# A change to a kernel

A Trainium2 kernel in raw Bass. Each change is traced through the code before it is run; then its result is given, and at the end why.

## The inputs

From the reference program:

~~~python
D_MODEL = 1024
BATCH = 1
SEQ = 256
DEPTH = 2
N_MIXERS = 2
N_GLA_LAYERS = (DEPTH + 1) // 2
N_SB_LAYERS = DEPTH // 2
D_FF = 2816
EPS = 1e-6
GLA_HEADS = 4
GLA_DK = D_MODEL // 2
GLA_DV = D_MODEL
GLA_HK = GLA_DK // GLA_HEADS
GLA_HV = GLA_DV // GLA_HEADS
GLA_GATE_RANK = 16
GLA_GATE_TAU = 16.0
GLA_CHUNK = 64
GLA_IN_COLS = GLA_DK + GLA_DK + GLA_DV + GLA_DV + GLA_GATE_RANK
SB_HEADS = 16
SB_HD = D_MODEL // SB_HEADS
SB_QBLOCK = 128
SB_IN_COLS = 3 * D_MODEL
DEPTH_2 = 1
N_META = 16
NORM_EPS = 1e-6
SSM_WIDTH = D_MODEL // 2
SSM_GROUP = 16
SSM_GROUPS = SSM_WIDTH // SSM_GROUP
SSM_STATE = 64
ML_WIDTH = D_MODEL
ML_HEADS = 4
ML_HEAD_DIM = ML_WIDTH // ML_HEADS
ML_CHUNK = 64
ML_CONV = 4
ML_QKV_BLOCK = 4
PEER_HEADS = 8
PEER_NKEYS = 128
PEER_EXPERTS = PEER_NKEYS * PEER_NKEYS
PEER_TOPK = 16
PEER_QDIM = 256
PEER_HALF = PEER_QDIM // 2
PEER_TOKEN_BLOCK = 256
IN_COLS = SSM_WIDTH + 2 * ML_WIDTH + 2 * D_MODEL
_drawn_inputs = setup_inputs
def setup_inputs(seed=0):
    out = dict(first_inputs(seed))
    for name, value in second_inputs(seed + 1).items():
        if name != "x":
            out[name + "_2"] = value
    return out
def setup_inputs(seed=0):
    import zlib
    import numpy as np
    out = dict(_drawn_inputs(seed))
    spreads = {}
    factors = {'ffn2_norm': 3.636,
     'gla_o_norm': 3.187,
     'ssm_a_re_2': 64.0,
     'ssm_a_im_2': 40.656,
     'ssm_log_dt_2': 42.64,
     'ssm_b_re_2': 51.456,
     'ssm_b_im_2': 51.44,
     'ssm_c_re_2': 53.32,
     'ssm_c_im_2': 53.64,
     'ssm_w_glu_2': 10.582,
     'ssm_b_glu_2': 178.587,
     'ml_conv_b_2': 3.092,
     'ml_norm_g_2': 4.697,
     'norm2_g_2': 5.113,
     'final_norm_g_2': 21.953,
     'ml_skip_2': 3.249}
    for name, (base, spread) in spreads.items():
        noise = np.random.default_rng([zlib.crc32(name.encode()), seed]).standard_normal(out[name].shape)
        drawn = base * np.exp(spread * noise) if base else spread * noise
        out[name] = __import__('jax').numpy.asarray(drawn.astype(out[name].dtype))
    for name, factor in factors.items():
        out[name] = (out[name] * factor).astype(out[name].dtype)
    return out
~~~

## The kernel

This version passes the check below. Parts that the changes do not touch are left out, as marked.

~~~python
from contextlib import ExitStack
import numpy as np
import concourse.bass as bass
from concourse import mybir
F32 = mybir.dt.float32
BF16 = mybir.dt.bfloat16
F32R = mybir.dt.float32r
U32 = mybir.dt.uint32
ACT = mybir.ActivationFunctionType
ALU = mybir.AluOpType
AX_X = mybir.AxisListType.X
P = 128
D = 1024
DC = D // P
SEQ = 256
# ... lines 16 to 21 left out
SB_H, SB_D = 16, 64
S5_C = 16
# ... lines 24 to 28 left out
ML_H, ML_D = 4, 256
# ... lines 30 to 43 left out
def packet_plan():
    at, n = {}, 0
    for name, count in (
# ... lines 47 to 50 left out
    ):
        at[name] = n
        n += count
# ... lines 54 to 57 left out
for _name, _width in (
    ("gains", 10 * DC), ("b_gk", 4), ("o_norm", 2), ("w_lr", DC * GLA_RANK),
    ("a_re", S5_C), ("a_im", S5_C), ("log_dt", S5_C), ("s5_d", 4), ("b_glu", 4),
    ("c_re", S5_C * 32), ("c_im", S5_C * 32), ("b_re", 4 * P), ("b_im", 4 * P),
# ... lines 62 to 89 left out
        elif len(dims) == 4:
            a = a.rearrange("p (a b c d) -> p a b c d", b=dims[1], c=dims[2], d=dims[3])
        return a
def bcast_rows(ap, i):
    return ap[:, i * D:(i + 1) * D].to_broadcast([P, D])
def spread(ap, n):
    return ap.unsqueeze(2).to_broadcast([ap.shape[0], ap.shape[1], n])
def bcast(ap, n):
    return ap.unsqueeze(1).to_broadcast([ap.shape[0], n, ap.shape[1]])
def raw_slot(k, n):
    return k.raw[:, n % RAW, :]
def parts_of(k, n):
    return k.split[:, n % SPLIT, 0, :], k.split[:, n % SPLIT, 1, :]
def wait_packet(k, pe, n):
    pe.wait_ge(k.lo_done, n + 1)
def matmul3(pe, out, w_hi, w_lo, x_hi, x_lo, start, stop, **kw):
    pe.matmul(out, w_hi, x_hi, start=start, stop=False, **kw)
    pe.matmul(out, w_hi, x_lo, start=False, stop=False, **kw)
    return pe.matmul(out, w_lo, x_hi, start=False, stop=stop, **kw)
def mm_packet(k, pe, n, out, t0=0, T=SEQ, kc=DC, col=0, chunks=None):
    hi, lo = (p.rearrange("p (c m) -> p c m", c=kc) for p in parts_of(k, n))
    for c in range(kc):
        if chunks is not None:
            pe.wait_ge(k.xl_ready, chunks + c + 1)
        last = matmul3(pe, out, hi[:, c, col:col + 128], lo[:, c, col:col + 128],
                       k.xs[:, 0, c, t0:t0 + T], k.xs[:, 1, c, t0:t0 + T], c == 0, c == kc - 1)
    return last
def refill(k, act, n, i=None):
    m = n + SPLIT
    if i is None:
        if m >= PACKETS:
            return
        act.wait_ge(k.tile_done, n + 1)
        act.wait_ge(k.landed[m % RAW], 16 * (m // RAW + 1))
    else:
        act.wait_ge(k.tile_done, i * BODY + (n + 1))
        act.wait_ge(k.landed[m % RAW], i * (16 * BODY // RAW) + 16 * (m // RAW + 1))
    act.activation(parts_of(k, m)[0], raw_slot(k, m), ACT.Copy).then_inc(k.hi_done, 1)
def split(k, dve, c, src, t0=0, T=SEQ):
# ... lines 129 to 137 stand in the diff
    for other, sem in k.stage_sem.items():
        if other != who:
            eng.wait_ge(sem, k.stage[who])
def norm_act(k, act, r, x, gain, T=SEQ, t0=0, between=lambda: None):
    made, k.x_made = k.x_made, [None] * DC
    for c in range(DC if gain is not None else 0):
        if made[c]:
            act.wait_ge(*made[c])
        g = k.small["gains"][:, gain * DC + c:gain * DC + c + 1]
        act.activation(k.xs[:, 0, c, t0:t0 + T], x[:, c, :], ACT.Copy, scale=g).then_inc(k.xh_ready, 1)
    between()
    for h in range(2):
        act.activation(k.sq[:, 4 * h:4 * h + 4, 0:T], x[:, 4 * h:4 * h + 4, :], ACT.Square).then_inc(k.sq_ready, 1)
    if r is None:
        return
    act.wait_ge(k.ss_ready, r + 1)
    act.activation(k.rms[:, 0:T], k.ps[:, 7, 0:T], ACT.Sqrt, bias=k.eps, scale=1.0 / D).then_inc(k.rms_ready, 1)
def norm_pe(k, pe, r, T=SEQ):
    for c in range(DC):
        if c % 4 == 0:
            pe.wait_ge(k.sq_ready, 2 * r + c // 4 + 1)
        last = pe.matmul(k.ps[:, 7, 0:T], k.ones, k.sq[:, c, 0:T], start=(c == 0), stop=(c == DC - 1))
    last.then_inc(k.ss_ready, 1)
def norm_low(k, dve, q, x, gain, T=SEQ, t0=0):
    for c in range(DC):
        g = k.small["gains"][:, gain * DC + c:gain * DC + c + 1]
        dve.wait_ge(k.xh_ready, DC * q + c + 1)
        dve.scalar_tensor_tensor(out=k.xs[:, 1, c, t0:t0 + T], in0=x[:, c, :], scalar=g,
                                 in1=k.xs[:, 0, c, t0:t0 + T].bitcast(F32), op0=ALU.mult, op1=ALU.subtract
                                 ).then_inc(k.xl_ready, 1)
def norm_rstd(k, dve, r, T=SEQ):
    dve.wait_ge(k.rms_ready, r + 1)
    k.dve(dve.reciprocal(k.rstd[:, 0:T], k.rms[:, 0:T]))
    k.dve.settle(dve)
def turned_pe(k, pe):
    for t in range(2):
        last = pe.matmul(k.ps[:, 6, t:t + 1], k.rstd[0:1, t * P:(t + 1) * P], k.ones[0:1, 0:1], start=True, stop=True)
    last.then_inc(k.turned, 1)
def turned_dve(k, dve, q):
# ... lines 177 to 196 left out
class Tiles:
    def __init__(self, k, engs):
        self.k, self.engs, self.base = k, engs, (k.dve_tiles, k.act_tiles)
        k.dve_tiles += engs.count("D")
        k.act_tiles += engs.count("A")
# ... lines 202 to 204 left out
    def wait_emptied(self, pe, n):
        if self.engs[n] == "D":
            pe.wait_ge(self.k.dve_emptied, self.base[0] + self.engs[:n + 1].count("D"))
        else:
            pe.wait_ge(self.k.act_emptied, self.base[1] + self.engs[:n + 1].count("A"))
def setup(k, block):
# ... lines 211 to 214 left out
    def _(dve):
# ... lines 216 to 220 left out
        k.dve(dve.memset(k.zero_bf, 0.0))
        k.dve(dve.memset(k.ones_row, 1.0))
    @block.gpsimd
    def _(pool):
# ... lines 225 to 241 left out
        k.pool(pool.affine_select(out=k.head_row, in_=k.head_row, compare_op=ALU.is_equal, fill=0.0, base=0,
                                  pattern=[[1, ML_H], [0, P]], channel_multiplier=-1))
# ... lines 244 to 251 left out
    for engine in (block.scalar, block.vector, block.tensor):
        engine(lambda e: e.wait_ge(k.consts_made, 1))
    all_end(k, block)
def warm_up(k, block):
    block.tensor(lambda pe: keep_warm(k, pe, WARM))
# ... lines 257 to 278 left out
def low_parts(k, block, first, last):
    @block.gpsimd
    def _(pool):
        def one(n, i=None):
            pool.wait_ge(k.hi_done, n + 1 if i is None else i * BODY + (n + 1))
            hi, lo = parts_of(k, n)
            pool.tensor_tensor(lo, raw_slot(k, n), hi.bitcast(F32), ALU.subtract).then_inc(k.lo_done, 1)
# ... lines 286 to 302 left out
def s5_steps(k, dve):
    sm = k.small
    t = k.s5_tmp
    n16 = S5_C
# ... lines 307 to 344 left out
    cre = sm["c_re"].rearrange("p (c m) -> p c m", c=S5_C)
    cim = sm["c_im"].rearrange("p (c m) -> p c m", c=S5_C)
    ar, ai = spread(k.s5_cre, 32), spread(k.s5_cim, 32)
    w = [k.s5_big[i // 2][:, :, 32 * (i % 2):32 * (i % 2) + 32] for i in range(4)]
    m = S5_C * 32
# ... lines 350 to 360 left out
    while n < S5_LAST:
# ... lines 362 to 364 left out
        for x, y, z, op in ((bc, bs, ec, ALU.subtract), (bs, bc, es, ALU.add)):
            yield tt(a, ec[:, :, 0:m], x, ALU.mult, S5_C * m)
            yield tt(b, es[:, :, 0:m], y, ALU.mult, S5_C * m)
            yield tt(z[:, :, n:n + m], a, b, op, S5_C * m)
# ... lines 369 to 399 left out
def feed_forward(k, block, q, gain, packet):
# ... lines 401 to 465 left out
    def _(pe):
        def half(w, b, n, wait, first=False):
            pe.wait_ge(k.lo_done, wait)
            hi, lo = (p.rearrange("p (c m) -> p c m", c=DC) for p in parts_of(k, n))
            for c in range(DC):
                if first:
                    pe.wait_ge(k.xl_ready, DC * e + c + 1)
                last = matmul3(pe, (gate_ps, up_ps)[w][b], hi[:, c, :], lo[:, c, :],
                               k.xs[:, 0, c, 0:SEQ], k.xs[:, 1, c, 0:SEQ], c == 0, c == DC - 1)
            last.then_inc(k.tile_done, 1)
        def down(b, n, wait, f, stop=False):
            pe.wait_ge(k.h_ready, f)
            pe.wait_ge(k.lo_done, wait)
            hi, lo = parts_of(k, n)
            for c in range(DC):
                last = matmul3(pe, y[:, c // 2, (c % 2) * SEQ:(c % 2 + 1) * SEQ], hi[:, c * P:(c + 1) * P],
                               lo[:, c * P:(c + 1) * P], k.h[:, b, 0, :], k.h[:, b, 1, :], False, stop,
                               skip_group_check=True)
            last.then_inc(k.tile_done, 1)
        half(0, 0, packet, packet + 1, first=True)
        for b in range(4):
            pe.matmul(y[:, b, :], k.zero_bf[:, 0:P], k.zero_bf, start=True, stop=False, skip_group_check=True)
        norm_pe(k, pe, r)
        half(1, 0, packet + 1, packet + 2)
        half(0, 1, packet + 2, packet + 3)
        pe.wait_ge(k.rms_ready, r + 1)
        half(1, 1, packet + 3, packet + 4)
        down(0, packet + 4, packet + 5, base + 1)
        with pe.Fori(0, (FT - 2) // 4) as i:
            for j in range(4):
                n = packet + 5 + 3 * j
                pe.wait_ge(k.h_ready, i * 4 + (base + 1 + j))
                half(0, j % 2, n, i * BODY + (n + 1))
                half(1, j % 2, n + 1, i * BODY + (n + 2))
                down((1 + j) % 2, n + 2, i * BODY + (n + 3), i * 4 + (base + 2 + j))
        n = packet + 3 * FT - 1
        down((FT - 1) % 2, n, n + 1, base + FT, stop=True)
        keep_warm(k, pe, WARM)
    k.x_made = [(k.x_added, 4 * q + c // 2 + 1) for c in range(DC)]
def add_projection(k, block, packet, ready, count):
    tiles = Tiles(k, ["D"] * 8)
    @block.tensor
    def _(pe):
        for n in range(8):
            if n == 0:
                pe.wait_ge(ready, count)
# ... lines 512 to 517 stand in the diff
            refill(k, act, packet + n)
    @block.vector
    def _(dve):
        for n in range(8):
            dve.wait_ge(k.tile_done, packet + n + 1)
            xb = k.x[:, n, META:TOK]
            dve.tensor_tensor(xb, k.ps[:, n % 4, 0:SEQ], xb, ALU.add).then_inc(k.dve_emptied, 1)
    k.x_made = [(k.tile_done, packet + 8)] * 4 + [(k.dve_emptied, tiles.base[0] + n + 1) for n in range(4, DC)]
def wide_packets(k, pe, n0, banks, free):
    for j in range(4):
        if j == 0:
            free()
        wait_packet(k, pe, n0 + j)
        hi, lo = (p.rearrange("p (c m) -> p c m", c=2) for p in parts_of(k, n0 + j))
        for t in range(2):
            for i in range(2):
                c = 2 * j + i
                last = matmul3(pe, k.ps[:, banks[t], :], k.xs[:, 0, c, t * P:(t + 1) * P],
                               k.xs[:, 1, c, t * P:(t + 1) * P], hi[:, i, :], lo[:, i, :], c == 0, c == DC - 1)
        last.then_inc(k.tile_done, 1)
def gated_linear_attention(k, block, gain):
    x = k.x[:, :, META:TOK]
    sm, ps = k.small, k.ps
    r, e0, cq = k.norms, k.early, k.turns
    k.norms += 1
    k.early += 1
    k.turns += 1
    mark = k.arena.at
    take = k.arena.take
    H, B, C = GLA_H, GLA_B, GLA_C
    qs, ks = take(H, SEQ), take(H, SEQ)
    vt = take(2, D)
    sg = take(DC, SEQ)
    lr = take(SEQ)
    zb_at = k.arena.at
    zb, az, cum = take(H, SEQ), take(H, SEQ), take(H, SEQ)
    la = zb
    up, down_ = take(H, B), take(H, B)
    off = [0]
# ... lines 557 to 564 left out
    tiles = Tiles(k, ["D"] * 20)
    p0 = AT["gla_in"]
    for engine in (block.scalar, block.vector, block.tensor):
        engine(lambda e: e.wait_ge(k.small_in, 16 * len(k.small_loads)))
    @block.scalar
    def _(act):
# ... lines 571 to 597 left out
        for n in range(8):
            refill(k, act, p0 + 16 + n)
            act.wait_ge(k.dve_emptied, tiles.base[0] + 13 + n)
# ... lines 601 to 607 left out
    def _(dve):
# ... lines 609 to 649 left out
        dve.wait_ge(k.dve_emptied, tiles.base[0] + 12)
# ... lines 651 to 692 left out
                                  ).then_inc(k.mix_ready, 1)
        for n in range(8):
            if n % 2 == 0:
                h = n // 2
                decayed(h)
                if h >= 2:
                    copied(h - 2)
                if h >= 1:
                    masked(h - 1)
            empty(n)
        copied(2)
        masked(3)
        dve.wait_ge(k.gla_silu, 8)
        dve.wait_ge(k.tile_done, p0 + 24)
        normed(0)
        normed(1)
        copied(3)
        normed(2)
        normed(3)
    @block.tensor
    def _(pe):
        def tile(n):
            f = n if n < 8 else n - 4
            tiles.wait_free(pe, f)
            wait_packet(k, pe, p0 + n)
            mm_packet(k, pe, p0 + n, ps[:, f % 4, 0:SEQ], chunks=None if n else DC * e0).then_inc(k.tile_done, 1)
        tile(0)
        norm_pe(k, pe, r)
        pe.wait_ge(k.gla_wlr, 1)
        for c in range(DC):
            last = pe.matmul(ps[0:GLA_RANK, 4, 0:SEQ], wlr[:, c, :], x[:, c, :], start=(c == 0), stop=(c == DC - 1))
        last.then_inc(k.gla_pe, 1)
        tile(1)
        pe.wait_ge(k.gla_lr, 1)
        turned_pe(k, pe)
        for h in range(H):
            last = pe.matmul(ps[:, 4 + h // 2, (h % 2) * SEQ:(h % 2 + 1) * SEQ],
                             k.w_gk2[:, h * P:(h + 1) * P], lr[0:GLA_RANK, :], start=True, stop=True)
# ... lines 731 to 736 stand in the diff
                    tiles.wait_free(pe, 8 + 2 * half + t)
            wide_packets(k, pe, p0 + 8 + 4 * half, (2 * half, 2 * half + 1), free)
        def scores(h):
            b = ps[:, 4 + h % 2, :]
            pe.wait_ge(k.gla_qk, 5 * (h + 1))
            if h >= 2:
                pe.wait_ge(k.gla_st, h - 1)
            q = lambda i: eq[:, h, C * i:C * (i + 1)]
            kk = lambda i, lo, n: ek[:, h, off[i] + lo:off[i] + lo + n]
            pe.matmul(b[0:C, 0:C], kk(0, 0, C), q(0), start=True, stop=True)
            pe.matmul(b[:, C:2 * C], kk(1, 0, P), q(1), start=True, stop=True)
            pe.matmul(b[:, 2 * C:3 * C], kk(2, 0, P), q(2), start=True, stop=True)
            pe.matmul(b[:, 3 * C:4 * C], kk(3, 0, P), q(3), start=True, stop=True)
            pe.matmul(b[0:C, 4 * C:5 * C], kk(2, P, C), q(2), start=True, stop=True)
            pe.matmul(b[:, 5 * C:6 * C], kk(3, P, P), q(3), start=True, stop=True).then_inc(k.gla_s, 1)
        def outputs(h):
            pe.wait_ge(k.gla_st, h + 1)
            if h >= 2:
                pe.wait_ge(k.gla_copied, h - 1)
                pe.wait_ge(k.gla_sq, h - 1)
            s = st[:, h % 2, :]
            for e in range(2):
                b = ps[:, 6 + h % 2, e * SEQ:(e + 1) * SEQ]
                v = lambda t: vt[:, t, h * GLA_V + e * P:h * GLA_V + (e + 1) * P]
                pe.matmul(b, v(0), s[:, 0:SEQ], start=True, stop=False, skip_group_check=True)
                last = pe.matmul(b[:, P:SEQ], v(1), s[:, SEQ:SEQ + P], start=False, stop=True, skip_group_check=True)
            last.then_inc(k.gla_o, 1)
        def squares(i):
            pe.wait_ge(k.gla_sq, 2 * i + 2)
            pe.wait_ge(k.gla_st, 3 + i)
            for h in (2 * i, 2 * i + 1):
                for e in range(2):
                    last = pe.matmul(ps[:, 4 + i, (h % 2) * SEQ:(h % 2 + 1) * SEQ], k.ones, osq[:, h, e * SEQ:(e + 1) * SEQ],
                                     start=(e == 0), stop=(e == 1))
            last.then_inc(k.gla_ss, 1)
        for h in range(H):
            tile(16 + 2 * h)
            tile(17 + 2 * h)
            scores(h)
            if h >= 1:
                outputs(h - 1)
# ... lines 778 to 783 stand in the diff
def stick_breaking(k, block, gain):
    x = k.x[:, :, META:TOK]
    ps = k.ps
    r, e0, cq = k.norms, k.early, k.turns
    k.norms += 1
    k.early += 1
    k.turns += 1
    mark = k.arena.at
    take = k.arena.take
    qs, ks = take(DC, SEQ), take(DC, SEQ)
    vt = take(2, D)
    ab, spl, w = take(2, 3 * P), take(2, 3 * P), take(2, 3 * P)
    tiles = Tiles(k, ["D"] * 20)
    p0 = AT["sb_in"]
    N3 = 3 * P
    diag = lambda a: a.rearrange("p (j t) -> p j t", j=3)[:, 0:3:2, :]
    mask = bcast(k.keep_gt, 2)
    bank = lambda h: (0, 1, 4, 5)[h % 4]
    @block.scalar
    def _(act):
        norm_act(k, act, r, x, gain, between=lambda: s5_functions(k, act, 0))
        for n in range(24):
            refill(k, act, p0 + n)
            if n == 1:
                s5_functions(k, act, 1)
        act.preload_act_table_set(EXP_AND_LN)
        for h in range(SB_H + 1):
            if h < SB_H:
                b = ps[:, bank(h), 0:N3]
                a = ab[:, h % 2, :]
                act.wait_ge(k.sb_z, h + 1)
                if h >= 2:
                    act.wait_ge(k.sb_sp, h - 1)
                k.act(act.activation(a, b, ACT.Abs))
                k.act.settle(act)
                k.act(act.activation(a, a, ACT.Exp, scale=-1.0))
                k.act.settle(act)
                act.activation(a, a, ACT.Ln, bias=k.one_col).then_inc(k.sb_ln, 1)
            if h >= 1:
# ... lines 823 to 826 left out
                act.activation(w[:, g % 2, :], ps[:, bank(g), 0:N3], ACT.Exp).then_inc(k.sb_exp, 1)
    @block.vector
    def _(dve):
# ... lines 830 to 838 left out
        beside(S5_ANGLES * (S5_C + S5_STEP))
# ... lines 840 to 856 left out
            beside(3 * S5_BESIDE)
        beside(10 ** 9)
        dve.engine_nop().then_inc(k.s5_begun, 1)
        gains = k.small["gains"]
        dve.tensor_tensor(k.both_gains, gains[:, GAIN["final"] * DC:(GAIN["final"] + 1) * DC],
                          gains[:, GAIN["norm1"] * DC:(GAIN["norm1"] + 1) * DC], ALU.mult).then_inc(k.gains_made, 1)
        for h in range(SB_H + 2):
            if h < SB_H:
                dve.wait_ge(k.sb_ln, h + 1)
                if h >= 2:
                    dve.wait_ge(k.sb_log, h - 1)
                s = spl[:, h % 2, :]
                k.dve(dve.scalar_tensor_tensor(out=s, in0=ps[:, bank(h), 0:N3], scalar=0.0, in1=ab[:, h % 2, :],
                                               op0=ALU.max, op1=ALU.add))
                k.dve.settle(dve)
                dve.tensor_tensor(diag(s), diag(s), mask, ALU.mult).then_inc(k.sb_sp, 1)
            if 1 <= h <= SB_H:
                g = h - 1
                dve.wait_ge(k.sb_exp, g + 1)
                s = diag(w[:, g % 2, :])
                dve.scalar_tensor_tensor(out=s, in0=s, scalar=1.0, in1=mask, op0=ALU.min, op1=ALU.mult
                                         ).then_inc(k.sb_w, 1)
            if h >= 2 and (h - 2) % 2 == 1:
                g = h - 2
                dve.wait_ge(k.sb_av, g + 1)
                split(k, dve, g // 2, ps[:, 6 + (g // 2) % 2, 0:SEQ]).then_inc(k.mix_ready, 1)
    @block.tensor
    def _(pe):
        for n in range(16):
            tiles.wait_free(pe, n)
            wait_packet(k, pe, p0 + n)
            mm_packet(k, pe, p0 + n, ps[:, n % 4, 0:SEQ], chunks=None if n else DC * e0).then_inc(k.tile_done, 1)
            if n == 0:
                norm_pe(k, pe, r)
            if n == 1:
                tiles.wait_emptied(pe, 0)
                turned_pe(k, pe)
        for half in range(2):
            def free():
# ... lines 896 to 901 stand in the diff
                b = ps[:, bank(h), :]
                lo = SB_D * (h % 2)
                kt, qt = ks[lo:lo + SB_D, h // 2, :], qs[lo:lo + SB_D, h // 2, :]
                if h >= 4:
                    pe.wait_ge(k.sb_exp, h - 3)
                pe.matmul(b[:, 0:SEQ], kt[:, 0:P], qt, start=True, stop=False, skip_group_check=True)
                pe.matmul(b[:, SEQ:N3], kt[:, P:SEQ], qt[:, P:SEQ], start=False, stop=False, skip_group_check=True
                          ).then_inc(k.sb_z, 1)
# ... lines 910 to 915 stand in the diff
                pe.matmul(b[:, SEQ:N3], k.neg_tri, s[:, SEQ:N3], start=False, stop=True, skip_group_check=True
# ... lines 917 to 922 stand in the diff
                lo = SB_D * (g % 2)
                b = ps[lo:lo + SB_D, 6 + (g // 2) % 2, :]
                v = lambda t: vt[:, t, g * SB_D:(g + 1) * SB_D]
                pe.matmul(b[:, 0:SEQ], v(0), w[:, g % 2, 0:SEQ], start=True, stop=False, skip_group_check=True)
                pe.matmul(b[:, P:SEQ], v(1), w[:, g % 2, SEQ:N3], start=False, stop=True, skip_group_check=True
                          ).then_inc(k.sb_av, 1)
    k.mixes += DC
    add_projection(k, block, AT["sb_out"], k.mix_ready, k.mixes)
    k.arena.at = mark
def between_act(k, act, r1, final, gain):
    r2 = r1 + 1
    gains = k.small["gains"]
    made, k.x_made = k.x_made, [None] * DC
    seq, meta = k.x[:, :, META:TOK], k.x[:, :, 0:META]
    act.wait_ge(k.gains_made, 1)
    for c in range(DC):
        act.wait_ge(*made[c])
        act.activation(k.xs[:, 0, c, META:TOK], seq[:, c, :], ACT.Copy, scale=k.both_gains[:, c:c + 1])
        act.activation(k.xs[:, 0, c, 0:META], meta[:, c, :], ACT.Copy, scale=gains[:, gain * DC + c:gain * DC + c + 1]
                       ).then_inc(k.xh_ready, 1)
    for h in range(2):
        act.activation(k.sq[:, 4 * h:4 * h + 4, 0:SEQ], seq[:, 4 * h:4 * h + 4, :], ACT.Square).then_inc(k.sq_ready, 1)
    act.activation(k.sq_gf[:, :, 0:META], meta, ACT.Square)
    for c in range(DC):
        i = act.activation(k.sq_gf[:, c, META:TOK], seq[:, c, :], ACT.Square, scale=gains[:, final * DC + c:final * DC + c + 1])
        if c % 4 == 3:
            i.then_inc(k.sq_ready, 1)
    act.wait_ge(k.ss_ready, r1 + 1)
    act.activation(k.rms[:, META:TOK], k.ps[:, 6, 0:SEQ], ACT.Identity, bias=k.eps_eps, scale=EPS / D).then_inc(k.eps_part, 1)
    act.activation(k.rms_first, k.ps[:, 6, 0:SEQ], ACT.Sqrt, bias=k.eps, scale=1.0 / D).then_inc(k.rms_ready, 1)
    act.wait_ge(k.var_made, 1)
    act.activation(k.rms, k.rstd, ACT.Sqrt).then_inc(k.rms_ready, 1)
def between_pe(k, pe, r1):
    for n, (sq, T, b) in enumerate(((k.sq, SEQ, 6), (k.sq_gf, TOK, 7))):
        for c in range(DC):
            if c % 4 == 0:
                pe.wait_ge(k.sq_ready, 2 * (r1 + n) + c // 4 + 1)
            last = pe.matmul(k.ps[:, b, 0:T], k.ones, sq[:, c, 0:T], start=(c == 0), stop=(c == DC - 1))
        last.then_inc(k.ss_ready, 1)
# ... lines 962 to 980 left out
def input_and_states(k, block, final, gain):
    ps, sm = k.ps, k.small
# ... lines 983 to 993 left out
    cre = sm["c_re"].rearrange("p (c m) -> p c m", c=S5_C)
    cim = sm["c_im"].rearrange("p (c m) -> p c m", c=S5_C)
    ec, es = k.s5_ec, k.s5_es
    p0, pg, po = AT["w_in"], AT["s5_glu"], AT["s5_out"]
    tiles = Tiles(k, ["D"] * 36)
    bank = (0, 1, 2, 7)
    y_ps = [ps[:, 5 + j // 2, (j % 2) * SEQ:(j % 2 + 1) * SEQ] for j in range(4)]
    @block.scalar
    def _(act):
        act.wait_ge(k.s5_made, 1)
        between_act(k, act, r, final, gain)
        for n in range(36):
            refill(k, act, p0 + n)
            if n >= 13:
                act.wait_ge(k.dve_emptied, tiles.base[0] + n)
                s = k.sig[:, n - 13, :]
                act.activation(s, s, ACT.Sigmoid)
        act.wait_ge(k.dve_emptied, tiles.base[0] + 36)
# ... lines 1012 to 1027 left out
    def _(dve):
# ... lines 1029 to 1031 left out
        def empty(n):
            dve.wait_ge(k.tile_done, p0 + n + 1)
            b = ps[:, bank[n % 4], :]
# ... lines 1035 to 1043 left out
        for c in range(S5_C):
# ... lines 1045 to 1052 left out
            dve.tensor_tensor(t4[:, 3, :], br, es[:, c, :], ALU.mult).then_inc(k.s5_bu_used, 1)
            k.dve.settle(dve)
            dve.wait_ge(k.s5_bu_used, c + 1)
# ... lines 1056 to 1086 left out
        dve.wait_ge(k.s5_h, S5_C)
# ... lines 1088 to 1104 left out
            s = k.sig[:, 8 + n, :]
            dve.tensor_tensor(s, s, ps[:, n, 0:SEQ], ALU.mult)
    @block.tensor
    def _(pe):
        def tile(n):
            if n == 3:
                pe.wait_ge(k.var_made, 1)
                pe.wait_ge(k.rms_ready, r + 1)
            tiles.wait_free(pe, n)
            wait_packet(k, pe, p0 + n)
            t0, T = (0, TOK) if n < 12 else (META, SEQ)
            mm_packet(k, pe, p0 + n, ps[:, bank[n % 4], 0:T], t0, T, chunks=None if n else DC * e0
                      ).then_inc(k.tile_done, 1)
        def bu(c):
            j, lo = c // 4, 32 * (c % 4)
            if c:
                pe.wait_ge(k.s5_bu_used, c)
            pe.matmul(ps[:, 3, 0:TOK], bre[lo:lo + 32, j, :], k.u[lo:lo + 32, j, :], start=True, stop=True,
                      tile_position=(lo, 0))
            pe.matmul(ps[:, 4, 0:TOK], bim[lo:lo + 32, j, :], k.u[lo:lo + 32, j, :], start=True, stop=True,
                      tile_position=(lo, 0)).then_inc(k.s5_bu, 1)
        def cu(c):
            j, lo = c // 4, 32 * (c % 4)
            pe.wait_ge(k.s5_h, c + 1)
            for i, w in enumerate((cre, cim)):
                last = pe.matmul(y_ps[j][lo:lo + 32], w[:, c, :], hh[:, c % 2, i, META:TOK],
                                 start=(i == 0), stop=(i == 1), tile_position=(0, lo))
            last.then_inc(k.s5_cu, 1)
        tile(0)
        between_pe(k, pe, r)
        for n in range(1, 5):
            tile(n)
        tiles.wait_emptied(pe, 3)
        bu(0)
        for c in range(S5_C):
            tile(5 + 2 * c)
            if c:
                cu(c - 1)
            if 6 + 2 * c < 36:
# ... lines 1144 to 1158 stand in the diff
        for n in range(4):
            wait_packet(k, pe, po + n)
            for i in range(2):
                last = mm_packet(k, pe, po + n, ps[:, 2 * n + i, 0:SEQ], kc=4, col=P * i)
            last.then_inc(k.tile_done, 1)
    all_end(k, block)
    k.arena.at = mark
def convolve(k, dve, c):
    cw = k.small["conv_w"].rearrange("p (c m) -> p c m", c=DC)
    xc = k.xc[:, c, :]
    k.dve(dve.tensor_scalar(xc, k.xm[:, c, 0:TOK], cw[:, c, 0:1], k.small["conv_b"][:, c:c + 1], ALU.mult, ALU.add))
    for j in range(1, 4):
        k.dve.settle(dve)
        i = dve.scalar_tensor_tensor(out=xc, in0=k.xm[:, c, j:j + TOK], scalar=cw[:, c, j:j + 1], in1=xc,
                                     op0=ALU.mult, op1=ALU.add)
        if j < 3:
            k.dve(i)
    i.then_inc(k.ml_conv, 1)
def block_diagonals(k, block):
    @block.gpsimd
    def _(pool):
        pool.wait_ge(k.s5_cu, S5_C)
        for m, name in enumerate(("wq", "wk", "wv")):
            for c in range(DC):
                w4 = k.small[name][:, 4 * c:4 * c + 4]
                last = pool.tensor_tensor(k.bd[:, m, c, :].rearrange("p (n j) -> p n j", j=4), bcast(w4, 32),
                                          spread(k.block4, 4), ALU.mult)
            last.then_inc(k.ml_bd, 1)
def silu_conv(k, act):
    act.preload_act_table(ACT.Silu)
    for c in range(DC):
        act.wait_ge(k.ml_conv, c + 1)
        act.activation(k.xc[:, c, :], k.xc[:, c, :], ACT.Silu).then_inc(k.ml_xc, 1)
def mlstm(k, block):
    ps, sm = k.ps, k.small
    mark = k.arena.at
    take = k.arena.take
    vt = take(3, D)
    k.arena.at = k.xc_end
# ... lines 1198 to 1205 left out
    ccol = take(3, ML_H)
# ... lines 1207 to 1217 left out
    R = slice(0, ML_H)
    @block.scalar
    def _(act):
# ... lines 1221 to 1224 left out
        act.activation(g8[0:2 * ML_H, :], ps[0:2 * ML_H, 4, 0:TOK], ACT.Identity, bias=k.b_if[:, :]).then_inc(k.ml_act, 1)
# ... lines 1226 to 1232 left out
        def decays(h):
# ... lines 1234 to 1237 left out
            for s, (lo, n) in enumerate(spans):
# ... lines 1239 to 1242 left out
        for h in range(ML_H):
# ... lines 1244 to 1246 left out
            act.activation(hsq[:, h % 2, :], hz[:, h % 2, :], ACT.Square).then_inc(k.ml_sq, 1)
            if h + 2 < ML_H:
                decays(h + 2)
            act.wait_ge(k.ml_ss, h + 1)
            act.activation(rms[:, h % 2, :], ps[:, 7, 0:SEQ], ACT.Sqrt, bias=k.eps, scale=1.0 / ML_D
                           ).then_inc(k.ml_rms, 1)
    @block.vector
    def _(dve):
# ... lines 1255 to 1280 left out
        for s, (lo, n) in enumerate(spans):
            last = dve.tensor_copy(ccol[0:n, s, :], ps[0:n, 4, 16 * s:16 * s + ML_H])
# ... lines 1283 to 1303 left out
                                     in1=dm[:, b, 2, P:SEQ], op0=ALU.mult, op1=ALU.mult).then_inc(k.ml_sT, 1)
        def divided(h):
            b = h % 2
            dve.wait_ge(k.ml_num, h + 1)
            k.dve(dve.scalar_tensor_tensor(out=den[:, b, :], in0=ps[:, 6, 0:SEQ], scalar=-1.0, in1=em[:, b, :],
                                           op0=ALU.mult, op1=ALU.max))
            k.dve.settle(dve)
            dve.tensor_tensor(den[:, b, :], ps[:, 6, 0:SEQ], den[:, b, :], ALU.max).then_inc(k.ml_den, 1)
            dve.wait_ge(k.ml_den, h + 1)
            k.dve(dve.reciprocal(den[:, b, :], den[:, b, :]))
            k.dve.settle(dve)
            hv = hz[:, b, :].rearrange("p (e t) -> p e t", e=2)
            k.dve(dve.tensor_tensor(hv, k.sig[:, 2 * h:2 * h + 2, :], bcast(den[:, b, :], 2), ALU.mult))
            k.dve.settle(dve)
            dve.tensor_tensor(hz[:, b, :], ps[:, 4 + b, :], hz[:, b, :], ALU.mult).then_inc(k.ml_hz, 1)
        def normed(h):
            b = h % 2
            dve.wait_ge(k.ml_hz, h + 1)
            dve.wait_ge(k.ml_rms, h + 1)
            k.dve(dve.reciprocal(rms[:, b, :], rms[:, b, :]))
            k.dve.settle(dve)
            for e in range(2):
                c = 2 * h + e
                he = hz[:, b, e * SEQ:(e + 1) * SEQ]
                k.dve(dve.scalar_tensor_tensor(out=he, in0=he, scalar=sm["ml_g"][:, c:c + 1], in1=rms[:, b, :],
                                               op0=ALU.mult, op1=ALU.mult))
                k.dve.settle(dve)
                k.dve(dve.scalar_tensor_tensor(out=k.sig[:, c, :], in0=xc[:, c, META:TOK],
                                               scalar=sm["ml_skip"][:, c:c + 1], in1=he,
                                               op0=ALU.mult, op1=ALU.add))
                k.dve.settle(dve)
                split(k, dve, c, k.sig[:, c, :]).then_inc(k.mix_ready, 1)
        weighted(0)
        for h in range(ML_H):
            if h + 1 < ML_H:
                weighted(h + 1)
            divided(h)
            if h:
                normed(h - 1)
# ... lines 1343 to 1348 stand in the diff
                pe.wait_ge(k.ml_bd, m + 1)
            if m < 2:
                pe.wait_ge(k.ml_xc, c + 1)
            if 4 <= n < 2 * DC + 4:
                pe.wait_ge(k.act_emptied, k.act_tiles + n - 3)
            elif n >= 4:
                pe.wait_ge(k.ml_vcopied, n - 3 - 2 * DC)
            src = xc[:, c, :] if m < 2 else k.xm[:, c, 3:3 + TOK]
            pe.matmul(ps[:, n % 4, 0:TOK], bd[:, m, c, :], src, start=True, stop=True).then_inc(k.ml_qkv, 1)
        pe.wait_ge(k.ml_vcopied, DC)
        pe.wait_ge(k.act_emptied, k.act_tiles + 2 * DC)
        for c in range(24):
            last = pe.matmul(ps[0:2 * ML_H, 4, 0:TOK], w_if[:, c, :], qkv[:, c // DC, c % DC, :],
                             start=(c == 0), stop=(c == 23))
        last.then_inc(k.ml_gate, 1)
        pe.wait_ge(k.ml_act, 1)
        pe.matmul(ps[R, 5, 0:TOK], k.ident[0:2 * ML_H, ML_H:2 * ML_H], g8[0:2 * ML_H, :], start=True, stop=True
                  ).then_inc(k.ml_gf, 1)
        for s, (lo, n) in enumerate(spans):
            for half in range(2):
                if s:
                    pe.wait_ge(k.ml_vtc, 2 * s + half - 1)
                for c in range(4 * half, 4 * half + 4):
                    last = pe.matmul(ps[0:n, 6 + half, (c % 4) * P:(c % 4 + 1) * P], k.xm[:, c, 3 + lo:3 + lo + n],
                                     bd[:, 2, c, :], start=True, stop=True)
                last.then_inc(k.ml_vt, 1)
        pe.wait_ge(k.ml_dve, 2)
        for s, (lo, n) in enumerate(spans):
            last = pe.matmul(ps[0:n, 4, 16 * s:16 * s + ML_H], cs[R, lo:lo + n], k.ident[R, R], start=True, stop=True)
        last.then_inc(k.ml_cc, 1)
        pe.wait_ge(k.ml_dve, 3)
        pe.wait_ge(k.ml_act, 3)
        def stab(h):
            if h >= 2:
                pe.wait_ge(k.ml_exp, h - 1)
            hr = k.head_row[R, h, :]
            pe.matmul(ps[:, h % 2, 0:SEQ], hr, mx[R, META:TOK], start=True, stop=True)
            pe.matmul(ps[:, h % 2, SEQ:2 * SEQ], hr, bb[R, META:TOK], start=True, stop=True).then_inc(k.ml_mb, 1)
        def scores(h):
            q = lambda e, lo, hi: qkv[:, 0, 2 * h + e, lo:hi]
            kk = lambda e, s: qkv[:, 1, 2 * h + e, spans[s][0]:spans[s][0] + spans[s][1]]
            if h >= 1:
                pe.wait_ge(k.ml_sT, h)
            for e in range(2):
                pe.matmul(ps[:, 2, 0:SEQ], kk(e, 1), q(e, META, TOK), start=(e == 0), stop=(e == 1))
            for e in range(2):
                pe.matmul(ps[0:META, 2, SEQ:2 * SEQ], kk(e, 0), q(e, META, TOK), start=(e == 0), stop=(e == 1))
            for e in range(2):
                last = pe.matmul(ps[:, 3, 0:P], kk(e, 2), q(e, META + P, TOK), start=(e == 0), stop=(e == 1))
            last.then_inc(k.ml_s, 1)
        def outputs(h):
            b = h % 2
            pe.wait_ge(k.ml_sT, h + 1)
            if h >= 1:
                pe.wait_ge(k.ml_hz, h)
            for e in range(2):
                o = ps[:, 4 + b, e * SEQ:(e + 1) * SEQ]
                v = lambda s: vt[0:spans[s][1], s, h * ML_D + e * P:h * ML_D + (e + 1) * P]
                pe.matmul(o, v(1), sT[:, b, 1, :], start=True, stop=False, skip_group_check=True)
                pe.matmul(o, v(0), sT[0:META, b, 0, :], start=False, stop=False, skip_group_check=True)
                pe.matmul(o[:, P:SEQ], v(2), sT[:, b, 2, P:SEQ], start=False, stop=True, skip_group_check=True)
            o = ps[:, 6, 0:SEQ]
            pe.matmul(o, k.ones, sT[:, b, 1, :], start=True, stop=False, skip_group_check=True)
            pe.matmul(o, k.ones[0:META, :], sT[0:META, b, 0, :], start=False, stop=False, skip_group_check=True)
# ... lines 1413 to 1418 stand in the diff
            for e in range(2):
                last = pe.matmul(ps[:, 7, 0:SEQ], k.ones, hsq[:, h % 2, e * SEQ:(e + 1) * SEQ], start=(e == 0), stop=(e == 1))
            last.then_inc(k.ml_ss, 1)
        stab(0)
        stab(1)
        scores(0)
        for h in range(ML_H):
            if h + 1 < ML_H:
                scores(h + 1)
            outputs(h)
# ... lines 1429 to 1434 stand in the diff
    k.arena.at = mark
def mix_out(k, block, ins):
    tiles = Tiles(k, ["D"] * 8)
    packet = AT["ml_out"]
    ps = k.ps
    @block.tensor
    def _(pe):
        for n in range(8):
# ... lines 1443 to 1448 stand in the diff
        act.dma_start(k.peer_keys, ins["keys"]).then_inc(k.keys_in, 16)
        for n in range(8):
            refill(k, act, packet + n)
    @block.vector
    def _(dve):
        for n in range(8):
            dve.wait_ge(k.tile_done, packet + n + 1)
            g, s = k.sig[:, 16 + n, :], k.sig[:, 8 + n, :]
            dve.tensor_tensor(g, g, ps[:, n % 4, 0:SEQ], ALU.mult).then_inc(k.dve_emptied, 1)
        dve.wait_ge(k.dve_emptied, tiles.base[0] + 8)
        k.dve(dve.tensor_tensor(k.sig[:, 8:16, :], k.sig[:, 8:16, :], k.sig[:, 16:24, :], ALU.add))
        k.dve.settle(dve)
        for c in range(DC):
            split(k, dve, c, k.sig[:, 8 + c, :]).then_inc(k.mix_ready, 1)
    k.mixes += DC
    add_projection(k, block, AT["w_out"], k.mix_ready, k.mixes)
def peer(k, block, gain, ins, out):
    ps = k.ps
    x = k.x[:, :, META:TOK]
    r, e0, cq = k.norms, k.early, k.columns
    k.norms += 1
    k.early += 1
    k.columns += 1
    take = k.arena.take
    NS = PE_SLOTS
    GROUPS = 2 * PE_H
    SLOTS = GROUPS * PE_K
    p0 = AT["peer_q"]
    tiles = Tiles(k, ["A"] * 16)
    keys, gain_row = k.peer_keys, k.peer_gain
    ring = [take(2 * D) for _ in range(NS - 2)]
    k.sq = take(DC, TOK)
    old = SMALL["c_re"][0]
    assert SMALL["b_im"][0] + SMALL["b_im"][1] - old == 2 * D
    ring.append(k.small_all[:, old:old + 2 * D])
    ring.append(k.sq.rearrange("p c t -> p (c t)")[:, 0:2 * D])
    qT, sc = take(4, SEQ), take(2, PE_H, 2 * PE_N)
    ht = (take(D), k.raw[:, 0, :])
    wk, cand = take(2, PE_N), take(2 * PE_N)
# ... lines 1488 to 1568 left out
    def _(pe):
        def tile(n):
            tiles.wait_free(pe, n)
            wait_packet(k, pe, p0 + n)
            mm_packet(k, pe, p0 + n, ps[:, n % 4, 0:SEQ], chunks=None if n else DC * e0).then_inc(k.tile_done, 1)
        def scores(h):
            tiles.wait_emptied(pe, 2 * h + 1)
# ... lines 1576 to 1588 left out
        def begin(t):
            for b in range(*banks[t]):
                pe.matmul(ps[:, b, :], k.zero_bf[:, 0:P], k.zero_bf, start=True, stop=False, skip_group_check=True)
# ... lines 1592 to 1619 left out
        tiles.wait_emptied(pe, 15)
# ... lines 1621 to 1625 left out
    def _(pool):
        def low(n):
            pool.wait_ge(k.hi_done, n + 1)
            hi, lo = parts_of(k, n)
            pool.tensor_tensor(lo, raw_slot(k, n), hi.bitcast(F32), ALU.subtract).then_inc(k.lo_done, 1)
# ... lines 1631 to 1738 left out
def name_semaphores(k, sem):
# ... lines 1740 to 1754 left out
    (k.s5_act, k.s5_er, k.s5_th, k.s5_h, k.s5_begun, k.s5_made, k.s5_y, k.s5_gelu, k.s5_sig,
     k.s5_bu, k.s5_bu_used, k.s5_cu, k.s5_ys, k.s5_yg) = (
        sem(n) for n in """s5_act s5_er s5_th s5_h s5_begun s5_made s5_y s5_gelu s5_sig s5_bu s5_bu_used s5_cu
        s5_ys s5_yg""".split())
    (k.ml_conv, k.ml_bd, k.ml_xc, k.ml_qkv, k.ml_gate, k.ml_act, k.ml_gf, k.ml_dve, k.ml_mb,
     k.ml_den, k.ml_exp, k.ml_hz, k.ml_ss, k.ml_s, k.ml_sq, k.ml_rms, k.ml_vcopied, k.ml_vt,
     k.ml_vtc, k.ml_cc, k.ml_num, k.ml_sT) = (
        sem(n) for n in """ml_conv ml_bd ml_xc ml_qkv ml_gate ml_act ml_gf ml_dve ml_mb ml_den ml_exp ml_hz
        ml_ss ml_s ml_sq ml_rms ml_vcopied ml_vt ml_vtc ml_cc ml_num ml_sT""".split())
# ... lines 1764 to 1767 left out
def build_program(nc, ins, out, upto=99, probe=None):
    with ExitStack() as ctx:
# ... lines 1770 to 1777 left out
        k.ps = ctx.enter_context(nc.psum_tensor("ps", [P, 8, 512], F32))
        k.zero_bf = ctx.enter_context(nc.sbuf_tensor("zero_bf", [P, 512], BF16))[:, :]
        k.w_gk2 = ctx.enter_context(nc.sbuf_tensor("w_gk2_sb", [GLA_RANK, GLA_H * P], F32))
        k.b_if = ctx.enter_context(nc.sbuf_tensor("b_if_sb", [2 * ML_H, 1], F32))
# ... lines 1782 to 1798 left out
        k.head_row = k.head_all.rearrange("p a b -> p (a b)").rearrange("p (h j) -> p h j", h=ML_H)[0:ML_H]
# ... lines 1800 to 1803 left out
        k.s5_r, k.s5_sin, k.s5_cos, k.s5_cre, k.s5_cim = (take(S5_C) for _ in range(5))
        k.s5_dt, k.s5_ere, k.s5_theta, k.s5_half = (take(S5_C) for _ in range(4))
        k.s5_tmp = [take(S5_C) for _ in range(6)]
# ... lines 1807 to 1829 left out
        k.s5_ec, k.s5_es = take(S5_C, TOK), take(S5_C, TOK)
        tables = k.arena.at
        k.rms_first = k.gate_t[:, 0, :]
        k.s5_big = [take(S5_C, P) for _ in range(2)]
# ... lines 1834 to 1868 left out
def lay_out(a):
# ... lines 1870 to 1900 left out
    def c_blocks(c):
        o = np.zeros((2, 64, S5_C, 2, 16), c.dtype)
        c = c.reshape(S5_C, 2, 16, 64)
# ... lines 1904 to 1930 left out
    return {
# ... lines 1932 to 1934 left out
        "w_gk2": a["gla_w_gk2"][0], "b_if": a["ml_b_if_2"][0].reshape(2 * ML_H, 1),
# ... lines 1936 to 1949 left out
~~~

## The check

Each version is built for the chip and then run in the instruction-level simulator with its race detector on. The run must end, and the outputs must be finite and agree with the reference within bounds. A version can fail by a data race, a semaphore race, a deadlock, NaN or inf, wrong values, a read of memory that it has not written, or a refusal by the build. The simulator fills memory that was never written with NaN and refuses most reads of bytes that still belong to an earlier tile. The race detector takes semaphore waits and drains, with what follows from them, as order. Queue order serves between TensorE's matmuls and transposes, except in the row-tile case below; on another engine it does not order a compute instruction's write after an earlier compute instruction's read, whatever the distance. It also counts as data races, when nothing orders them, two engines on one PSUM bank and 32-partition quadrant, reads included; two matmuls from different row tiles of one tiling mode into one bank and quadrant; and two Pool instructions in which different Q7 cores both read or both write the same 16 partitions, the cores being counted from each operand's start partition. A wait on an engine's compute instruction covers its earlier compute instructions. Most reads of SBUF or PSUM bytes last written under another tensor's name are refused, padding included.

## Change 1, to the kernel above

~~~diff
--- before.py
+++ after.py
@@ -129,9 +129,9 @@
     k.dve(dve.tensor_copy(k.xs[:, 0, c, t0:t0 + T], src))
     k.dve.settle(dve)
     return dve.tensor_tensor(k.xs[:, 1, c, t0:t0 + T], src, k.xs[:, 0, c, t0:t0 + T].bitcast(F32), ALU.subtract)
-def keep_warm(k, pe, count):
+def keep_warm(k, pe, count, bank=4, lo=0):
     for _ in range(count):
-        pe.matmul(k.ps[:, 4, :], k.zero_bf[:, 0:P], k.zero_bf, start=True, stop=True)
+        pe.matmul(k.ps[:, bank, lo:512], k.zero_bf[:, 0:P], k.zero_bf[:, lo:512], start=True, stop=True)
 def stage_end(k, eng, who):
     k.stage[who] += 1
     eng.drain().then_inc(k.stage_sem[who], 1)
@@ -512,6 +512,7 @@
             tiles.wait_free(pe, n)
             wait_packet(k, pe, packet + n)
             mm_packet(k, pe, packet + n, k.ps[:, n % 4, 0:SEQ]).then_inc(k.tile_done, 1)
+        keep_warm(k, pe, 18)
     @block.scalar
     def _(act):
         for n in range(8):
@@ -731,6 +732,7 @@
         last.then_inc(k.gla_pe, 1)
         for n in range(2, 8):
             tile(n)
+        keep_warm(k, pe, 24)
         for half in range(2):
             def free():
                 for t in range(2):
@@ -778,6 +780,8 @@
         squares(0)
         outputs(3)
         squares(1)
+        tiles.wait_emptied(pe, 16)
+        keep_warm(k, pe, 60, 0)
     k.mixes += DC
     add_projection(k, block, AT["gla_out"], k.mix_ready, k.mixes)
     k.arena.at = mark
@@ -896,6 +900,7 @@
                 for t in range(2):
                     tiles.wait_free(pe, 16 + 2 * half + t)
             wide_packets(k, pe, p0 + 16 + 4 * half, (2 * half, 2 * half + 1), free)
+        keep_warm(k, pe, 8)
         tiles.wait_emptied(pe, 19)
         for h in range(SB_H + 2):
             if h < SB_H:
@@ -910,6 +915,8 @@
             if 1 <= h <= SB_H:
                 g = h - 1
                 b, s = ps[:, bank(g), :], spl[:, g % 2, :]
+                if g == 0:
+                    keep_warm(k, pe, 22)
                 pe.wait_ge(k.sb_sp, g + 1)
                 pe.matmul(b[:, 0:SEQ], k.neg_tri, s[:, 0:SEQ], start=False, stop=False, skip_group_check=True)
                 pe.matmul(b[:, P:SEQ], k.neg_ones, s[:, SEQ:N3], start=False, stop=False, skip_group_check=True)
@@ -917,6 +924,8 @@
                           ).then_inc(k.sb_log, 1)
             if h >= 2:
                 g = h - 2
+                if g == 0:
+                    keep_warm(k, pe, 12, 5)
                 pe.wait_ge(k.sb_w, g + 1)
                 if g >= 4 and g % 2 == 0:
                     pe.wait_ge(k.mix_ready, k.mixes + g // 2 - 1)
@@ -1144,15 +1153,18 @@
                 tile(6 + 2 * c)
             if c + 1 < S5_C:
                 bu(c + 1)
+        pe.wait_ge(k.s5_bu_used, S5_C)
+        keep_warm(k, pe, 28, 3)
         cu(S5_C - 1)
+        keep_warm(k, pe, 30, 3)
         pe.wait_ge(k.s5_ys, 4)
-        pe.wait_ge(k.s5_bu_used, S5_C)
         tiles.wait_emptied(pe, 35)
         for n in range(2):
             wait_packet(k, pe, pg + n)
             for i in range(2):
                 last = mm_packet(k, pe, pg + n, ps[:, 2 * n + i, 0:SEQ], kc=4, col=P * i)
             last.then_inc(k.tile_done, 1)
+        keep_warm(k, pe, 32)
         pe.wait_ge(k.s5_yg, 4)
         pe.wait_ge(k.s5_sig, 4)
         pe.wait_ge(k.s5_y, 4)
@@ -1343,6 +1355,7 @@
         normed(ML_H - 1)
     @block.tensor
     def _(pe):
+        keep_warm(k, pe, 10)
         for n in range(3 * DC):
             m, c = n // DC, n % DC
             if c == 0:
@@ -1413,6 +1426,7 @@
             pe.matmul(o[:, P:SEQ], k.ones, sT[:, b, 2, P:SEQ], start=False, stop=True, skip_group_check=True
                       ).then_inc(k.ml_num, 1)
         def squares(h):
+            keep_warm(k, pe, 32, 3, SEQ)
             pe.wait_ge(k.ml_sq, h + 1)
             if h >= 1:
                 pe.wait_ge(k.ml_rms, h)
@@ -1429,6 +1443,7 @@
             if h + 2 < ML_H:
                 stab(h + 2)
             squares(h)
+        keep_warm(k, pe, 40, 3, SEQ)
     k.act_tiles += 2 * DC
     k.mixes += 2 * ML_H
     all_end(k, block)
@@ -1443,6 +1458,7 @@
             tiles.wait_free(pe, n)
             wait_packet(k, pe, packet + n)
             mm_packet(k, pe, packet + n, ps[:, n % 4, 0:SEQ]).then_inc(k.tile_done, 1)
+        keep_warm(k, pe, 44)
     @block.scalar
     def _(act):
         act.dma_start(k.peer_gain, bcast_rows(ins["rows"], 0)).then_inc(k.rows_in, 16)
~~~

### Trace

1. Hunks in order.
- `keep_warm` gains `bank=4, lo=0`: it writes `k.ps[:, bank, lo:512]`, all 128 partitions, start and stop set.
- `add_projection`: 18 matmuls into bank 4 after tile 7.
- Gated attention: 24 into bank 4 after tile 7.
- Gated attention end: `tiles.wait_emptied(pe, 16)`, then 60 into bank 0.
- Stick breaking: 8 into bank 4 before the heads; 22 into bank 4 at g=0 before `sb_sp`; 12 into bank 5 at g=0 before `sb_w`.
- `input_and_states`: the `s5_bu_used` wait moves up; 28 and 30 into bank 3 around `cu(15)`; 32 into bank 4 after the glu packets.
- `mlstm`: 10 into bank 4 at the start; 32 into bank 3, columns 256:512, at the head of each `squares(h)`; 40 more there at the end.
- `mix_out`: 44 into bank 4 after its tiles.

2. Operand legality. The moving operand becomes `k.zero_bf[:, lo:512]`, 512 or 256 bf16 columns, from a tensor memset in setup. The output is `lo:512`, equal in width and within one 2 KiB bank. The weights `zero_bf[:, 0:P]` are 128 by 128. Both uses are legal, and the old callers keep bank 4 and lo 0.

3. `add_projection`, bank 4. Its DVE block reads only `k.ps[:, n % 4, 0:SEQ]`, banks 0 to 3. Could a previous reader still be on bank 4? Tile 0 waits `ready, count`, the full `mix_ready`. In stick breaking that is all eight splits, each behind `sb_av`, which sits behind `sb_w` and so `sb_exp`; the bank 4 reads are over. In gated attention the last `normed` follows the use of the squares. After `mix_out` the readers use banks 0 to 3. The `mix_ready` wait closes it.

4. Gated attention, 24 into bank 4. The gate product of heads 0 and 1 lies in bank 4, written after tile 1. Has its reader finished when tile 7 has been issued? Tile 7 waits emptied tiles and `lo_done` for packet p0+7, which comes from ACT's `hi_done`. Whether the reader precedes those instructions lies in lines 571 to 597 and 609 to 649, left out. This remains undecided and is not counted.

5. Gated attention end, bank 0. `tile(n)` for n=16..23 uses f=12..19 and bank f % 4; bank 0 is used at f=12 and f=16. `wait_emptied(pe, 16)` waits for base+17, so the last bank 0 read is complete. The DVE loop of `empty(n)` runs all eight before `normed`, with no dependence on the added wait, so no cycle arises. `scores`, `outputs` and `squares` use banks 4 to 7. Closed.

6. Stick breaking. `bank(h)` gives 0, 1, 4, 5 for h=0..3. The 8 matmuls precede h=0. At h=1 the z products of heads 0 and 1 are in banks 0 and 1; g=0 puts 22 into bank 4, which head 2 first writes at h=2. At h=2 head 2 is in bank 4; the 12 go to bank 5, which head 3 writes at h=3. Neither bank holds live data. Do the bits left set disturb head 3? Its first matmul has `start=True`, which by the Trainium skill's PSUM page clears the bits of the whole bank over the written quadrants. For older readers, feed-forward's `down` waits `h_ready` up to base+FT, after its gate and up reads. Closed.

7. `input_and_states`. `bu(c)` writes banks 3 and 4; tiles use banks 0, 1, 2, 7 and `y_ps` banks 5, 6. `s5_bu_used` reaches 16 only after DVE's products of c=15, the same signal that frees the banks for the next `bu`. Is there a cycle from moving the wait? `bu(15)` is issued at c=14, `cu(14)` at c=15, before the wait; DVE's products for c=15 precede its `s5_h` increment 16, and need nothing from `cu(15)`. The row tile of `bu(15)` is (96, 0), but the DVE wait orders it before the fillers. The glu packets then write banks 0 to 3 after the fillers on the same TensorE, with `start=True`. The 32 into bank 4 meet no reader: DVE is done with it, and `s5_out` refills it later. Closed.

8. `mlstm` start. The preceding stage ends in `all_end`, and bank 4 is first written for data by the gate matmuls, later in TensorE order. Closed.

9. `squares(h)`, bank 3. Who else uses bank 3? `scores(h)` writes `ps[:, 3, 0:P]` on all 128 partitions and increments `ml_s`. The consumer is DVE's `weighted`, whose last instruction has `in1=dm[:, b, 2, P:SEQ]` and increments `ml_sT`; the full reading lines are left out, but `scores` waits `pe.wait_ge(k.ml_sT, h)` before reusing banks 2 and 3, so that increment marks the end of the reads.
TensorE at h=0:
- `scores(1)`: waits `ml_sT` >= 1, writes banks 2 and 3, `ml_s` becomes 2.
- `outputs(0)`: waits `ml_sT` >= 1, writes banks 4 and 6.
- `stab(2)`: waits `ml_exp` >= 1, writes bank 0.
- `squares(0)`: 32 fillers into bank 3, and only then `pe.wait_ge(k.ml_sq, h + 1)`.
DVE at h=0: `weighted(1)` needs the output of `scores(1)`, reads bank 3 and raises `ml_sT` to 2; then `divided(0)`.

10. Is there any order between the fillers and the read by `weighted(1)`? The read comes after `ml_s` = 2. The fillers come after `ml_sT` >= 1 and `ml_exp` >= 1. The first covers `weighted(0)` alone. The second counts ACT's decays, which precede their use by DVE and cannot show that the score read has finished. The `ml_sq` wait would give order, since ACT's square follows `ml_hz` of `divided(0)`, which DVE issues after `weighted(1)`; but it stands after the fillers. Nothing orders the two.

11. Does `lo=SEQ` save it? It keeps the scores' columns 0:128 intact, so the values survive in a simulator that only moves data. The Trainium skill's PSUM page says two engines on one bank and quadrant collide even at disjoint columns, and the check counts this as a data race. The fillers cover all four quadrants. The same pattern repeats at h=1 with `scores(2)` (`outputs(1)` waits `ml_sT` >= 2, the read ends at 3) and at h=2 with `scores(3)`. At h=3 there are no further scores and `outputs(3)` waits `ml_sT` >= 4, so `squares(3)` and the final 40 are ordered.

12. `mix_out`: `mlstm` ends in `all_end`, and DVE there reads banks 0 to 3. Bank 4 is free. Closed.

13. Weighing. The fillers wait on nothing new, so no deadlock is forecast, and no live data is overwritten in the traced places. The missing order in `squares(0)`, bank 3 written by TensorE against DVE's read of the head 1 scores, holds on every schedule. The undecided gate bank of step 4 would be a fault of the same class. The forecast is a data race through a PSUM bank conflict.

Verdict before the run: it fails with a data race (chance of passing: 5 in 100).

### Result

The version failed with a data race.

~~~text
PsumBankConflict: PSUM bank conflict (core 0): PE WRITE(ps) and the earlier DVE READ(ps) both use PSUM bank 3, partitions 0-31, and nothing orders them: the earlier instruction is DVE instruction #1241 and engine PE is only synchronized with DVE instructions through #1234.
Prior Instruction I-9157 : DVE TensorScalarPtr out=[dt.float32@arena_set+20787:[[32700, 128], [1, 128]]] in=[dt.float32@ps_set+1536:[[4096, 128], [1, 128]], 0.0625, dt.float32@arena_set+20787:[[32700, 128], [1, 128]]] op0=AluOpType.mult reverse0=False op1=AluOpType.mult reverse1=False apply_transpose=False is_tensor_scalar_addr=False is_scalar_tensor_tensor=True is_tensor_tensor_scan=False negate_second_output=False  update:S[ml_sT]++1
Current Instruction I-9459 :  PE Matmult out=[dt.float32@ps_set+1792:[[4096, 128], [1, 256]]] in=[dt.bfloat16@zero_bf_set+256:[[512, 128], [1, 256]], dt.bfloat16@zero_bf_set:[[512, 128], [1, 128]]] start_tensor_calc=True stop_tensor_calc=True tile_size=(128, 128) tile_position=(0, 0) 
~~~

## Trying a fix

Step 10 found it: PE I-9459, the filler in `squares` writing bank 3 from ps offset 1792, is unordered after DVE #1241, the `weighted` read at 1536. That read, I-9157, itself raises `ml_sT`. Waiting for its count `h + 2`, capped at `ML_H`, orders every head's fillers.

~~~diff
--- before.py
+++ after.py
@@ -1427,4 +1427,5 @@
                       ).then_inc(k.ml_num, 1)
         def squares(h):
+            pe.wait_ge(k.ml_sT, min(h + 2, ML_H))
             keep_warm(k, pe, 32, 3, SEQ)
             pe.wait_ge(k.ml_sq, h + 1)
~~~

`weighted(h + 1)` needs `scores(h + 1)` and `stab(h + 1)`, both issued before `squares(h)`, and DVE runs it before `divided(h + 1)` and `normed(h)`, so no cycle shows. Its `ml_sT` increment ends the bank 3 reads; at h=3 the cap asks for 4, already met. Further increments come later on the same DVE. The remaining risk lies in left-out waits of `weighted` and in the later fillers of `mix_out` and `add_projection`, which use bank 4 beside readers of banks 0 to 3. Chance of passing: 88 in 100.

The patched version passed the check.

The run confirms that waiting for the `ml_sT` count of `weighted(h + 1)` orders the fillers of `squares(h)` and brings no deadlock; it was not run on a chip. This cures the fault and keeps every filler. It gives up the fillers' overlap with that read. Placing them behind the printed `ml_sq` wait should also order them, given that ACT's square waits for `ml_hz` in lines left out, but they would no longer fill that wait. The try named the left-out waits of `weighted` as a risk; in the run they closed no cycle.

## Why change 1 failed

The deciding rule is in the check and in the Trainium skill's PSUM page: two engines on one bank and 32-partition quadrant need order, whatever the columns. Before the change, at h=0 and h=1, TensorE's next write to bank 3 was in `scores(h + 2)`, behind the `ml_sT` wait that ends the read. By that page an actual overlap on a chip raises `PSUM_COLLISION` and can corrupt the read; not run.

The trace in hindsight. The forecast was right. Step 10 decided it, with the bank from step 9 and the disjoint columns from step 11; these three hold.

Step 13 is wrong that the fillers wait on nothing new: the change adds `tiles.wait_emptied(pe, 16)` before the 60 fillers, as step 5 says, and moves the `s5_bu_used` wait ahead of the 28, as step 7 says. Neither wait has a part in this failure.

Step 6 on feed-forward's gate and up reads, step 7 on the order of DVE's products before `s5_h`, and step 10 on ACT's decays rest on left-out lines. Step 4's doubt about the gate product in bank 4 concerns fillers that stay in the patched version, so the simulator's check finds them ordered; the chip is not run.

To carry over. When dummy matmuls are added to keep TensorE busy, list every other engine's reads and writes of the target bank in the quadrants that the fillers write. Each engine's latest access before them must be ordered ahead of them, as by a wait that TensorE has already passed, and any later access must be ordered after them. Free columns in that bank are not enough, and a covering wait placed after the fillers does not help.
